# A change to a kernel

A Trainium2 kernel in raw Bass. Each change is traced through the code before it is run; then its result is given, and at the end why.

## The inputs

From the reference program:

~~~python
D_MODEL = 1024
BATCH = 1
SEQ = 256
DEPTH = 4
DEC_BATCH = 8
DEC_SEQ = 1
PAST_LEN = 2048
PAGE_SIZE = 128
N_MIXERS = 3
D_FF = 4 * D_MODEL
RMS_EPS = 1e-6
NEG_BIG = -1e30
GDN_HEADS = 8
GDN_DK = D_MODEL // GDN_HEADS
GDN_DV = D_MODEL // GDN_HEADS
GDN_KEY = GDN_HEADS * GDN_DK
GDN_VAL = GDN_HEADS * GDN_DV
GDN_CONV_CH = 2 * GDN_KEY + GDN_VAL
GDN_IN = GDN_CONV_CH + GDN_VAL + 2 * GDN_HEADS
CONV_W = 4
GDN_CHUNK = 64
ML_HEADS = 4
ML_DV = D_MODEL // ML_HEADS
ML_DK = ML_DV // 2
ML_IN = ML_HEADS * (2 * ML_DK + ML_DV) + D_MODEL + 2 * ML_HEADS
ML_CHUNK = 64
GATE_CAP = 15.0
RW_HEAD = 64
RW_HEADS = D_MODEL // RW_HEAD
RW_DECAY_LORA = 64
RW_A_LORA = 64
RW_GATE_LORA = 160
RW_GN_EPS = 64e-5
N_GDN_LAYERS = (DEPTH + 2) // 3
N_MLSTM_LAYERS = (DEPTH + 1) // 3
N_RWKV_LAYERS = DEPTH // 3
kernel_name = "hybrid_gdn_mlstm_rwkv7_decode_step"
~~~

The reference program's inputs, by name, type and shape:

~~~text
x_prompt: float32 [1, 256, 1024]
x_sample: float32 [8, 1, 1024]
state_gdn_conv: float32 [2, 8, 3, 3072]
state_gdn_S: float32 [2, 8, 8, 128, 128]
state_mlstm_C: float32 [1, 8, 4, 128, 256]
state_mlstm_n: float32 [1, 8, 4, 128]
state_mlstm_m: float32 [1, 8, 4]
state_rwkv_shift: float32 [1, 8, 1024]
state_rwkv_S: float32 [1, 8, 16, 64, 64]
norm_mix: float32 [4, 1024]
norm_ffn: float32 [4, 1024]
norm_final: float32 [1024]
gdn_w_in: float32 [2, 1024, 4112]
gdn_conv_w: float32 [2, 3072, 4]
gdn_a_log: float32 [2, 8]
gdn_dt_bias: float32 [2, 8]
gdn_norm_w: float32 [2, 128]
gdn_w_out: float32 [2, 1024, 1024]
ml_w_in: float32 [1, 1024, 3080]
ml_b_if: float32 [1, 8]
ml_norm_w: float32 [1, 1024]
ml_w_out: float32 [1, 1024, 1024]
rw_mu: float32 [1, 6, 1024]
rw_w_rkv: float32 [1, 3, 1024, 1024]
rw_w_o: float32 [1, 1024, 1024]
rw_w0: float32 [1, 1024]
rw_w1: float32 [1, 1024, 64]
rw_w2: float32 [1, 64, 1024]
rw_a0: float32 [1, 1024]
rw_a1: float32 [1, 1024, 64]
rw_a2: float32 [1, 64, 1024]
rw_g1: float32 [1, 1024, 160]
rw_g2: float32 [1, 160, 1024]
rw_k_k: float32 [1, 1024]
rw_k_a: float32 [1, 1024]
rw_r_k: float32 [1, 16, 64]
rw_lnx_w: float32 [1, 1024]
rw_lnx_b: float32 [1, 1024]
ffn_w1: float32 [4, 1024, 4096]
ffn_w2: float32 [4, 4096, 1024]
~~~

## The kernel

This version passes the check below. Parts that the changes do not touch are left out, as marked.

~~~python
import concourse.bass as bass
from concourse import mybir
from contextlib import ExitStack
import math
F32 = mybir.dt.float32
F32R = mybir.dt.float32r
ALU = mybir.AluOpType
ACT = mybir.ActivationFunctionType
AX = mybir.AxisListType
P = 128
D = 1024
KT = D // P
SEQ = 256
NS = 8
T = SEQ + NS
C = 128
FF = 4 * D
DEPTH = 4
GH = 8
MH = 4
RH = 16
UNIT = 256
UT = UNIT // P
# ... lines 24 to 26 left out
GATE_CAP = 15.0
HD = 64
# ... lines 29 to 33 left out
RW_LN_SHIFT = 10.0 * math.log(2.0)
# ... lines 35 to 40 stand in the diff
class Counts:
    def __init__(self):
        self.waited, self.given, self.handed = {}, {}, {}
        self.tiles = self.units = self.parts = 0
    def seen(self, sem, n=1):
        self.waited[sem] = self.waited.get(sem, 0) + n
        return self.waited[sem]
    def up(self, sem, n=1):
        self.given[sem] = self.given.get(sem, 0) + n
        return n
    def own(self, sem):
        return self.given.get(sem, 0)
    def expect(self, sem, n=1):
        self.handed[sem] = self.handed.get(sem, 0) + n
        return self.handed[sem]
def flat(ap, n):
    names = "abcd"[:len(ap.shape)]
    v = ap.rearrange(" ".join(names) + " -> (" + " ".join(names) + ")")
    return v.rearrange("(r n) -> r n", n=n)
def hybrid_trunk(nc, a, o):
    ctx = ExitStack()
    with ctx:
        place = {}
        def sb(name, shape):
            place[name] = nc.sbuf_base
            return ctx.enter_context(nc.sbuf_tensor(name, shape, F32))
        x = sb("x", [P, KT, T])
        hn = sb("hn", [P, KT, T])
        acts = sb("acts", [P, 8 * KT, T])
# ... lines 70 to 75 stand in the diff
        vec1 = sb("vec1", [P, P])
# ... lines 77 to 85 stand in the diff
        rows = sb("rows", [P, 5, T + NS])
        cols = sb("cols", [P, 4, 16])
        rstd = sb("rstd", [P, 2, T])
# ... lines 89 to 100 left out
        lnc = sb("lnc", [P, 2])
        glm = sb("glm", [P, 4 * GH])
# ... lines 103 to 108 stand in the diff
        X6, Z6, M6, PX6 = (tri[:, i].rearrange("p a (b c) -> p (a b) c", b=2) for i in range(4))
# ... lines 110 to 121 left out
        RG = rows[:, 2]
# ... lines 123 to 128 left out
        def semaphore(name):
            return ctx.enter_context(nc.semaphore(name))
# ... lines 131 to 138 left out
        ms_ev = semaphore("ms_ev")
# ... lines 140 to 159 left out
        gexp_ok = semaphore("gexp_ok")
        gln_ok = semaphore("gln_ok")
# ... lines 162 to 164 left out
        rstd_ok = semaphore("rstd_ok")
# ... lines 166 to 168 left out
        mln_ok = gexp_ok
# ... lines 170 to 173 left out
        mgate_ev = semaphore("mgate_ev")
        rk_ev = semaphore("rk_ev")
# ... lines 176 to 178 left out
        gabs_ok = semaphore("gabs_ok")
        os_ok = semaphore("os_ok")
# ... lines 181 to 184 left out
        mabs_ok = gabs_ok
        mbias_ok = os_ok
# ... lines 187 to 193 left out
        ar_ok = semaphore("ar_ok")
# ... lines 195 to 197 left out
        cum_ev = semaphore("cum_ev")
        dot_ev = semaphore("dot_ev")
# ... lines 200 to 204 left out
        hn_ok = semaphore("hn_ok")
# ... lines 206 to 210 left out
        shT_ev = semaphore("shT_ev")
# ... lines 212 to 214 left out
        conv_ev = cum_ev
        g_ok = ar_ok
        gate_ev = dot_ev
# ... lines 218 to 229 left out
        nT_ev = shT_ev
# ... lines 231 to 237 left out
        lin_rdy = semaphore("lin_rdy")
        whi_ok = semaphore("whi_ok")
        wlo_ok = semaphore("wlo_ok")
        hnh_ok = semaphore("hnh_ok")
        hnl_ok = semaphore("hnl_ok")
# ... lines 243 to 245 left out
        gn2_mm = semaphore("gn2_mm")
# ... lines 247 to 257 left out
        mgate_mm = gn2_mm
# ... lines 259 to 262 left out
        gate_mm = semaphore("gate_mm")
# ... lines 264 to 267 left out
        cum_mm = semaphore("cum_mm")
# ... lines 269 to 275 left out
        rg_mm = semaphore("rg_mm")
        shT_mm = semaphore("shT_mm")
        sw_mm = semaphore("sw_mm")
        vec_T = semaphore("vec_T")
        x_T = semaphore("x_T")
        conv_T = cum_mm
# ... lines 282 to 292 left out
        nT_mm = rg_mm
# ... lines 294 to 303 left out
        gp_in = semaphore("gp_in")
        consts = semaphore("consts")
        crow_in = semaphore("crow_in")
        lm_ok = semaphore("lm_ok")
        nrow_in = semaphore("nrow_in")
# ... lines 309 to 311 left out
        vec_in = semaphore("vec_in")
        wba_in = semaphore("wba_in")
# ... lines 314 to 360 left out
        ac_step = semaphore("ac_step")
        dv_step = semaphore("dv_step")
        po_step = semaphore("po_step")
        w_in = [semaphore(f"w_in{n}") for n in range(RING)]
        def A(i, n=1):
            return acts[:, 8 * i:8 * (i + n), :]
# ... lines 367 to 381 left out
        def rowbuf(i, nrow, ncol):
            return acts[0:nrow, 8 * i:, :].rearrange("p a b -> p (a b)")[:, 0:ncol]
        swin = rowbuf(7, P, 24 * NS * 4).rearrange("p (n s j) -> p n s j", n=24, s=NS)
        trif = tri[:].rearrange("p a m c -> p (a m c)")
        ml_read = trif[:, 4 * D:4 * D + MH * (2 * P + 1)].rearrange("p (h v) -> p h v", h=MH)
        nrow = trif[0:MH * NS, 4 * D + 1100:4 * D + 1100 + P]
        msm = trif[:, 4 * D + 1300:4 * D + 1940].rearrange("p (i n) -> p i n", n=MH * NS)
# ... lines 389 to 410 left out
        early = A(2).rearrange("p a b -> p (a b)")[:, 4 * T:8 * T]
# ... lines 412 to 459 left out
        def on(name, shape, base, tiles=0):
# ... lines 461 to 464 left out
        gdn_hi = on("gdn_hi", [P, KT, T], "acts", 4 * KT)
        mlstm_hi = on("mlstm_hi", [P, KT, T], "acts", 3 * KT)
        mixer_lo = on("mixer_lo", [P, KT, T], "hn")
        MVM, krow_m, vrow_m = (nc.alloc_sbuf_tensor_at(n, [P, w], F32R, offset=place["tri"] + 4 * at)
                               for n, w, at in (("mvm", NS * 2 * P, 0), ("krow_m", P, 3520), ("vrow_m", 2 * P, 3648)))
# ... lines 470 to 478 stand in the diff
        units, made = [], {lin_rdy: 0, w_part: 0, lo_mm: 0, wlo_ok: 0}
# ... lines 480 to 528 left out
        for n, (copies, _) in enumerate(units):
# ... lines 530 to 544 left out
        def _(sp):
# ... lines 546 to 568 left out
        def _(pe):
            count = Counts()
            last_read = {}
            def mm(out, lhsT, rhs, start=True, stop=True):
                return nc.tensor.matmul(out, lhsT, rhs, start=start, stop=stop)
# ... lines 574 to 581 stand in the diff
                    last = mm(ps[b][:, 0:T], ones[:], sq[:, 0, :], True, summed == KT)
                    count.seen(sq_ok, summed)
                for k in range(summed, KT):
                    pe.wait_ge(sq_ok, count.seen(sq_ok))
                    last = mm(ps[b][:, 0:T], ones[:], sq[:, k, :], k == 0, k == KT - 1)
                last.then_inc(ms_mm, count.up(ms_mm))
                last_read[b] = ms_ev, count.expect(ms_ev)
# ... lines 589 to 605 left out
            def split_linear(hi, lo, n_cols, evac, ready, kch=1, hooks=(), banks=8):
                for u in range(n_cols // UNIT):
                    for kc in range(kch):
                        for t in range(UT):
# ... lines 610 to 623 left out
                            else:
                                last.then_inc(lin_rdy, count.up(lin_rdy))
                                done = evac(UT * u + t) if banks < 8 else evac
# ... lines 627 to 633 left out
                    if kch > 1:
# ... lines 635 to 640 stand in the diff
                        pe.wait_ge(lm_ok, count.seen(lm_ok))
# ... lines 642 to 654 left out
                    for h in range(2):
# ... lines 656 to 660 left out
                        for m in range(8 * h, 8 * h + 8):
                            at = slice((m % 8) * HD, (m % 8 + 1) * HD)
# ... lines 663 to 671 left out
                        if (l, 2 + h) in fill:
# ... lines 673 to 695 stand in the diff
                    pe.wait_ge(*last_read[b])
# ... lines 697 to 700 left out
                def cumulate_decays():
# ... lines 702 to 712 left out
                def sum_squares():
                    pe.wait_ge(l2sq_ok, count.seen(l2sq_ok))
                    b = 6
                    pe.wait_ge(*last_read[b])
                    for h in range(GH):
                        hot = ehot[:, 31 - h:63 - h]
                        mm(ps[b][64:96, 0:T], hot, A(5, 2)[:, GH + h, :], h == 0, h == GH - 1)
                        mm(ps[b][96:128, 0:T], hot, A(5, 2)[:, h, :], h == 0, h == GH - 1)
                    pe.wait_ge(kqs_ok, count.seen(kqs_ok))
                    mm(ps[b][:, T:T + GH * NS], ones[:], qk_s).then_inc(sums_mm, count.up(sums_mm))
                    last_read[b] = smp_ok, count.expect(smp_ok)
# ... lines 724 to 744 left out
                def decay_exponents():
# ... lines 746 to 766 left out
                def grams():
# ... lines 768 to 774 stand in the diff
                    pe.wait_ge(st_in, count.seen(st_in, 16))
                    b = 6
                    pe.wait_ge(*last_read[b])
                    for g in range(2):
                        cut = slice(g * P, (g + 1) * P)
# ... lines 780 to 951 left out
# ... lines 952 to 973 stand in the diff
# ... lines 974 to 979 left out
                def cumulate_forget():
# ... lines 981 to 994 left out
                def sample_gates():
# ... lines 996 to 1006 left out
                def sample_rows():
# ... lines 1008 to 1039 left out
                def outer_pair(h, q):
# ... lines 1041 to 1047 stand in the diff
                osq0, mo0 = count.waited.get(osq_ok, 0), count.waited.get(mo_ok, 0)
                def sample_norm():
# ... lines 1050 to 1052 left out
                    sq = msm[:, 14:16].rearrange("p a (b s) -> p (a b) s", s=NS).rearrange("p (h r) s -> p h r s", r=2)
# ... lines 1054 to 1419 left out
            for k in range(KT):
# ... lines 1421 to 1423 left out
                tp(ps[b][:, SEQ:T], rowbuf(3, NS, D)[:, k * P:(k + 1) * P]).then_inc(x_T, count.up(x_T))
                last_read[b] = x_upd, count.expect(x_upd)
            pe.wait_ge(vec_in, count.seen(vec_in, 16 * VEC_LOADS))
            b = 0
            pe.wait_ge(*last_read[b])
            tp(ps[b][:, 0:P], rowbuf(0, P, P))
# ... lines 1430 to 1440 stand in the diff
                for h in range(2):
# ... lines 1442 to 1448 left out
        def _(ac):
            count = Counts()
            def act(out, in_, f, bias=0.0, scale=1.0):
                return nc.scalar.activation(out, in_, f, bias=bias, scale=scale)
            def exp_ln_table():
                nc.scalar.preload_act_table_set("natural_log_exp_and_others")
            def c(i, n=P):
                return cst[0:n, i:i + 1]
            def rsqrt(out, tmp, in_, eps, scale, evac, done, exp_bias=None, power=-0.5):
                act(tmp, in_, ACT.Ln, bias=eps, scale=scale).then_inc(evac, count.up(evac))
# ... lines 1459 to 1471 stand in the diff
                if count.parts >= SPLITS:
                    used, value = parts[count.parts - SPLITS][2]
                    ac.wait_ge(used, value)
# ... lines 1475 to 1480 stand in the diff
                    act(hi[:, k, :], hn[:, k, :], ACT.Copy).then_inc(hnh_ok, count.up(hnh_ok))
            def out_projection(i):
                ac.wait_ge(lin_rdy, count.tiles + 1)
# ... lines 1484 to 1497 left out
            def mlp(i):
# ... lines 1499 to 1513 left out
                for n in range(FF // P - LEAD):
# ... lines 1515 to 1538 stand in the diff
                    if n < 16:
                        ac.wait_ge(ac_step, count.own(ac_step))
                        act(A(5, 2)[:, n, 0:SEQ], acts[:, n, 0:SEQ], ACT.Square)
                ac.wait_ge(cw_in, 16 * (j + 1))
                for n in range(32):
# ... lines 1544 to 1546 left out
                    if n < 24:
                        act(tail[:, n, :], src[:, SEQ - 3:T], ACT.Copy)
                        act(acts[:, n, 0:SEQ], src[:, 0:SEQ], ACT.Copy, scale=cw[:, n, 3:4]).then_inc(pre_ok, count.up(pre_ok))
                    else:
# ... lines 1551 to 1556 stand in the diff
                        ac.wait_ge(sconv_ok, count.seen(sconv_ok))
# ... lines 1558 to 1639 left out
                for n in range(6):
                    ac.wait_ge(tl_mm, count.seen(tl_mm))
                    act(rowbuf(5, 3 + NS, 3 * D)[:, n * 512:(n + 1) * 512], ps[TL_BANKS[n]][0:3 + NS, :], ACT.Copy).then_inc(
# ... lines 1643 to 1664 stand in the diff
                        ac.wait_ge(mkv_mm, count.seen(mkv_mm))
                        act(ml_srow, ps[6][:, 0:2 * P], ACT.Copy).then_inc(mkv_ev, count.up(mkv_ev))
                    ac.wait_ge(lin_rdy, count.tiles)
                    if n == 14:
                        ac.wait_ge(mrow_ok, count.seen(mrow_ok))
                        act(rows[0:MH, 3, SEQ:], rows[0:MH, 3, SEQ:], ACT.Exp)
                        act(rows[0:MH, 4, 0:T], rows[0:MH, 4, 0:T], ACT.Exp).then_inc(mrow_exp, count.up(mrow_exp))
                    act(acts[:, n, :], ps[(count.tiles - 1) % 4][:, 0:T], ACT.Copy if n < 16 else ACT.Sigmoid).then_inc(
# ... lines 1673 to 1678 stand in the diff
                    e = ml_e[:, h]
                    act(e[:, 1, :], ps[0][:, C:SEQ], ACT.Exp, bias=cols[:, 1, h:h + 1], scale=-1.0)
                    act(e[:, 0::2, :], e[:, 0::2, :], ACT.Exp, scale=-1.0).then_inc(mE_exp, count.up(mE_exp))
                    act(cols[:, 3, 2 * h:2 * h + 2], cols[:, 2, 2 * h:2 * h + 2], ACT.Exp).then_inc(
# ... lines 1683 to 1873 left out
            at = 0
            for w, n in ((a["norm_mix"], 32), (a["norm_ffn"], 32), (a["norm_final"], 8), (a["ml_norm_w"], 8), (a["rw_mu"], 48)):
                ac.dma_start(rowbuf(0, P, P)[at:at + n, :], flat(w, P)).then_inc(vec_in, 16)
                at += n
            at = 0
            for name, n in (("rw_w0", 8), ("rw_a0", 8), ("rw_k_k", 8), ("rw_k_a", 8), ("rw_r_k", 8), ("rw_lnx_w", 8),
                            ("rw_lnx_b", 8), ("gdn_norm_w", 2)):
# ... lines 1881 to 1892 stand in the diff
                    ac.wait_ge(y_mm, count.seen(y_mm))
                    last = act(rowbuf(1 + t, n, D)[:, h * 512:(h + 1) * 512], ps[2 * t + h][0:n, :], ACT.Copy)
                    last.then_inc(y_ev, count.up(y_ev))
        @block.vector
        def _(dv):
            count = Counts()
            def tt(out, in0, in1, op):
                return nc.vector.tensor_tensor(out, in0, in1, op)
            def ts(out, in0, s0, op0, s1=None, op1=None):
                if op1 is None:
                    return nc.vector.tensor_scalar(out, in0, s0, None, op0)
                return nc.vector.tensor_scalar(out, in0, s0, s1, op0, op1)
            def stt(out, in0, s, op0, in1, op1):
# ... lines 1906 to 1917 stand in the diff
                tt(h1[:, n % 2, :], ps[(count.tiles - 1) % 8][:, 0:T], rstd[:, 1, :], ALU.mult).then_inc(dv_step, count.up(dv_step))
                dv.wait_ge(dv_step, count.own(dv_step))
                tt(x[:, n, :], x[:, n, :], h1[:, n % 2, :], ALU.add).then_inc(x_upd, count.up(x_upd))
# ... lines 1921 to 1924 left out
            def weight_lo():
                n, t, _, space = parts[count.parts]
                count.parts += 1
                dv.wait_ge(whi_ok, count.parts)
# ... lines 1929 to 1938 stand in the diff
                        dv.wait_ge(ml_out, prompt_stores(i))
                dv.wait_ge(hnh_ok, count.seen(hnh_ok))
                stt(hn_split[:, 1, k, :], x[:, k, :], vec1[:, V_FFN + KT * i + k:V_FFN + KT * i + k + 1], ALU.mult,
                    hn_split[:, 0, k, :], ALU.subtract).then_inc(hnl_ok, count.up(hnl_ok))
# ... lines 1943 to 1995 left out
            def gdn(j):
                def conv_states():
                    for h in range(2):
                        dv.wait_ge(conv_T, count.seen(conv_T))
# ... lines 2000 to 2031 stand in the diff
                    tt(swin[:, a0:a1], swin[:, a0:a1], bc(cw[:, a0:a1], NS, 2), ALU.mult).then_inc(dv_step, count.up(dv_step))
                    dv.wait_ge(dv_step, count.own(dv_step))
                    nc.vector.tensor_reduce(acts[:, a0:a1, SEQ:T], swin[:, a0:a1], AX.X, ALU.add).then_inc(
                        sconv_ok, count.up(sconv_ok))
                dv.wait_ge(cw_in, count.seen(cw_in, 16))
                for n in range(24):
                    dv.wait_ge(pre_ok, count.seen(pre_ok))
                    src = ps[n % 4]
                    for tap in range(3):
# ... lines 2041 to 2043 left out
                        if tap < 2:
                            last.then_inc(dv_step, count.up(dv_step))
# ... lines 2046 to 2051 stand in the diff
                    if n == 11:
                        dv.wait_ge(gc_mm, count.seen(gc_mm))
                        copy(RG[0:2 * GH, 0:SEQ], ps[5][0:2 * GH, 0:SEQ]).then_inc(dv_step, count.up(dv_step))
# ... lines 2055 to 2131 left out
                def sample_gates():
# ... lines 2133 to 2184 left out
                gate_columns(3)
# ... lines 2186 to 2198 stand in the diff
                ts(r[1][:, 0:T], r[1][:, 0:T], GATE_CAP, ALU.mult).then_inc(dv_step, count.up(dv_step))
# ... lines 2200 to 2205 stand in the diff
                dv.wait_ge(mg_ok, count.own(mg_ok))
                s = slice(SEQ, T)
# ... lines 2208 to 2210 left out
                tt(r[2][:, s], r[3][:, s], r[0][:, s], ALU.max).then_inc(dv_step, count.up(dv_step))
                dv.wait_ge(dv_step, count.own(dv_step))
                tt(r[3][:, s], r[3][:, s], r[2][:, s], ALU.subtract).then_inc(dv_step, count.up(dv_step))
# ... lines 2214 to 2220 stand in the diff
                for _ in range(5):
                    weight_lo()
# ... lines 2223 to 2574 left out
            dv.wait_ge(vec_T, count.seen(vec_T))
            copy(vec1[:], ps[0][:, 0:P])
# ... lines 2577 to 2583 stand in the diff
        @block.gpsimd
        def _(po):
            count = Counts()
            gp_ = nc.gpsimd
            def load(dst, src, done):
                po.dma_start(dst, src).then_inc(done, count.up(done, 16))
# ... lines 2590 to 2601 left out
            def masks():
# ... lines 2603 to 2624 left out
                def done(ins):
                    ins.then_inc(po_step, count.up(po_step))
                    po.wait_ge(po_step, count.own(po_step))
                for g, r in enumerate(halves):
                    at = slice(g * HD, (g + 1) * HD)
# ... lines 2630 to 2707 left out
            def sum_squares(sq, n):
                po.wait_ge(sq_ok, count.seen(sq_ok))
                for k in range(1, n):
                    po.wait_ge(sq_ok, count.seen(sq_ok))
                    if k > 1:
                        po.wait_ge(po_step, count.own(po_step))
                    last = gp_.tensor_tensor(sq[:, 0, :], sq[:, 0, :], sq[:, k, :], ALU.add)
                    if k < n - 1:
                        last.then_inc(po_step, count.up(po_step))
                last.then_inc(ssq_ok, count.up(ssq_ok))
                count.seen(sq_ok, KT - n)
            def load_gdn(i):
# ... lines 2720 to 2731 stand in the diff
                if i:
                    load(st[:], a["state_gdn_S"][j].rearrange("s h k v -> k (s h) v"), st_in)
            def mlstm(j):
                po.wait_ge(mrow_ok, count.seen(mrow_ok))
                load(o["m_p"][0, 0].rearrange("(h a) -> h a", a=1), rows[0:MH, 2, 0:1], ml_out)
# ... lines 2737 to 2742 left out
                for h in range(MH):
                    load(o["n_s"][0, :, h, :], nout[h * NS:(h + 1) * NS, :], ml_out)
                load(o["n_p"][0, 0], nout[32:36, :], ml_out)
# ... lines 2746 to 2757 stand in the diff
                po.wait_ge(ss_out, state_stores(0))
                load(st[:].rearrange("p (n r) v -> p n (r v)", r=2), a["state_mlstm_C"][0].rearrange("s h k v -> k (s h) v"), st_in)
            def rwkv(j):
# ... lines 2761 to 2793 left out
                for n in range(2):
# ... lines 2795 to 2801 stand in the diff
                for s in range(NS):
                    load(rS[:, :, s, :], a["state_rwkv_S"][0, s].rearrange("(q h) v k -> (h v) q k", h=2), rS_in)
            count.seen(sq_ok, KT)
            for i in range(DEPTH):
                (load_gdn, load_mlstm, load_rwkv)[i % 3](i)
                if i == 0:
# ... lines 2808 to 2814 stand in the diff
                dst = o["y_p"][0, t * P:(t + 1) * P, :] if t < 2 else o["y_s"][:, 0, :]
                load(dst, rowbuf(1 + t, n, D), y_out)
# ... lines 2817 to 2850 left out
~~~

## The check

Each version is built for the chip and then run in the instruction-level simulator with its race detector on. The run must end, and the outputs must be finite and agree with the reference within bounds. A version can fail by a data race, a semaphore race, a deadlock, NaN or inf, wrong values, a read of memory that it has not written, or a refusal by the build. The simulator fills memory that was never written with NaN and refuses most reads of bytes that still belong to an earlier tile. The race detector takes semaphore waits and drains, with what follows from them, as order. Queue order serves between TensorE's matmuls and transposes, except in the row-tile case below; on another engine it does not order a compute instruction's write after an earlier compute instruction's read, whatever the distance. It also counts as data races, when nothing orders them, two engines on one PSUM bank and 32-partition quadrant, reads included; two matmuls from different row tiles of one tiling mode into one bank and quadrant; and two Pool instructions in which different Q7 cores both read or both write the same 16 partitions, the cores being counted from each operand's start partition. A wait on an engine's compute instruction covers its earlier compute instructions. Most reads of SBUF or PSUM bytes last written under another tensor's name are refused, padding included.

## Change 1, to the kernel above

~~~diff
--- before.py
+++ after.py
@@ -35,6 +35,7 @@
 VEC_LOADS = 13
 SPLITS = 4
 LEAD = 3
+EARLY = 2
 V_MIX, V_FFN, V_FINAL, V_ML, V_MU = 0, 32, 64, 72, 80
 V_W0, V_A0, V_KK, V_KA, V_RK, V_LNW, V_LNB, V_GN = 0, 8, 16, 24, 32, 40, 48, 56
 ONE, EPS, QSCALE, RW_SHIFT, RW_EPS, ZERO = range(6)
@@ -70,6 +71,8 @@
         ring = sb("ring", [P, RING, KT, UNIT])
         st = sb("st", [P, 64, P])
         ident = sb("ident", [P, P])
+        wba = sb("wba", [P, KT, 2 * GH])
+        wb_hi = ctx.enter_context(nc.sbuf_tensor("wb_hi", [P, P], F32R))
         ones = sb("ones", [P, P])
         upper = sb("upper", [P, P])
         negm = sb("negm", [P, P])
@@ -77,9 +80,8 @@
         vec2 = sb("vec2", [P, 58])
         pair = sb("pair", [P, P])
         cst = sb("cst", [P, 6])
-        wba = sb("wba", [P, KT, 2 * GH])
         cw = sb("cw", [P, 24, 4])
-        gp = sb("gp", [GH, 4])
+        gates_p = sb("gp", [40, 4])
         tail = sb("tail", [P, 24, 3 + NS])
         tri = sb("tri", [P, 6, 8, P])
         vk = sb("vk", [P, 2, 8, P])
@@ -103,6 +105,7 @@
         gl = sb("gl", [P, 4 * GH])
         rep = sb("rep", [P, GH + 2])
         sel4 = sb("sel4", [P, P])
+        gp = gates_p[0:GH]
         ps = [ctx.enter_context(nc.psum_tensor(f"ps{i}", [P, 512], F32)) for i in range(8)]
         AT, X, Z, QK, M, PX = (tri[:, i] for i in range(6))
         halves = (slice(0, HD), slice(HD, P))
@@ -470,9 +473,11 @@
         MVS = nc.alloc_sbuf_tensor_at("mvs", [P, 2, D], F32R, offset=place["hn"])
         krow_r, vrow_r = (nc.alloc_sbuf_tensor_at(n, [P, 2 * P], F32R, offset=place["rows"] + 4 * (T + NS) * i)
                           for i, n in enumerate(("krow_r", "vrow_r")))
+        wb_lo = nc.alloc_sbuf_tensor_at("wb_lo", [P, P], F32R, offset=place["wba"])
+        wb_raw = wba[:].rearrange("p k n -> p (k n)")
+        wb_at = wb_raw.rearrange("p (a q k h) -> p a q k h", a=2, q=2, k=4)
         hn_split = nc.alloc_sbuf_tensor_at("hn_split", [P, 2, KT, T], F32R, offset=place["tri"])
         h1_split = nc.alloc_sbuf_tensor_at("h1_split", [P, 2, FF // P, T], F32R, offset=place["acts"])
-        squares = trif[:, 0:KT * T].rearrange("p (k t) -> p k t", k=KT)
         relu = trif[:, 2 * KT * T:(2 * KT + 4) * T].rearrange("p (n t) -> p n t", n=4)
         h1 = trif[:, (2 * KT + 4) * T:(2 * KT + 6) * T].rearrange("p (n t) -> p n t", n=2)
         gdn_out = []
@@ -574,8 +579,7 @@
             def tp(out, in_):
                 n = in_.shape[0]
                 return nc.tensor.transpose(out, in_, ident[0:n, 0:n])
-            def norm(sq, summed=0):
-                b = 7
+            def norm(sq, summed=0, b=7):
                 pe.wait_ge(*last_read[b])
                 if summed:
                     pe.wait_ge(ssq_ok, count.seen(ssq_ok))
@@ -635,6 +639,15 @@
                         count.tiles += UT
                     if u in hooks:
                         hooks[u]()
+            def gate_products(hi, b, done):
+                pe.wait_ge(*last_read[b])
+                for k in range(KT):
+                    cut = slice(64 * (k // 4) + 8 * (k % 4), 64 * (k // 4) + 8 * (k % 4) + 40)
+                    out = ps[b][0:40, 0:T]
+                    mm(out, wb_hi[:, cut], hi[:, k, :], k == 0, False)
+                    mm(out, wb_hi[:, cut], mixer_lo[:, k, :], False, False)
+                    last = mm(out, wb_lo[:, cut], hi[:, k, :], False, k == KT - 1)
+                last.then_inc(done, count.up(done))
             def invert64(fill, x_, m_, z_, px_):
                 for l in range(LEVELS64):
                     for h in range(2):
@@ -673,23 +686,19 @@
                             fill[l, 2 + h]()
                 pe.wait_ge(Q_ev, count.seen(Q_ev))
             def gdn(j):
-                pe.wait_ge(crow_in, count.seen(crow_in, 16))
-                for h in range(2):
-                    b = 4 + h
-                    pe.wait_ge(*last_read[b])
-                    for n in range(12):
-                        last = tp(ps[b][:, 24 * n:24 * n + 24], rowbuf(4, 24, 3 * D)[:, (12 * h + n) * P:(12 * h + n + 1) * P])
-                    last.then_inc(conv_T, count.up(conv_T))
-                    last_read[b] = conv_ev, count.expect(conv_ev)
-                pe.wait_ge(wba_in, count.seen(wba_in, 16))
-                b = 6
-                pe.wait_ge(*last_read[b])
-                for k in range(KT):
-                    pe.wait_ge(hn_ok, count.seen(hn_ok))
-                    mm(ps[b][0:GH, 0:T], wba[:, k, GH:2 * GH], hn[:, k, :], k == 0, k == KT - 1)
-                    last = mm(ps[b][32:32 + GH, 0:T], wba[:, k, 0:GH], hn[:, k, :], k == 0, k == KT - 1)
-                last.then_inc(gate_mm, count.up(gate_mm))
-                last_read[b] = gate_ev, count.expect(gate_ev)
+                count.seen(hnl_ok)
+                def gates():
+                    gate_products(gdn_hi, 6, gate_mm)
+                    last_read[6] = gate_ev, count.expect(gate_ev)
+                def conv_states():
+                    pe.wait_ge(crow_in, count.seen(crow_in, 16))
+                    for h in range(2):
+                        b = 4 + h
+                        pe.wait_ge(*last_read[b])
+                        for n in range(12):
+                            last = tp(ps[b][:, 24 * n:24 * n + 24], rowbuf(4, 24, 3 * D)[:, (12 * h + n) * P:(12 * h + n + 1) * P])
+                        last.then_inc(conv_T, count.up(conv_T))
+                        last_read[b] = conv_ev, count.expect(conv_ev)
                 def log_decays_to_columns():
                     pe.wait_ge(g_ok, count.seen(g_ok))
                     b = 4
@@ -768,7 +777,7 @@
                     gram(2, 0)
                     gram(3, 1)
                 split_linear(gdn_hi, mixer_lo, 4 * D, lambda n: taps_ok if n < 24 else gdn_ev, hnl_ok, banks=4,
-                             hooks={3: log_decays_to_columns, 5: cumulate_decays, 11: sum_squares, 13: decay_exponents,
+                             hooks={0.5: gates, 0: conv_states, 3: log_decays_to_columns, 5: cumulate_decays, 11: sum_squares, 13: decay_exponents,
                                     14: query_exponents, 15: grams})
                 def sample_products():
                     pe.wait_ge(smp_ok, count.seen(smp_ok))
@@ -952,22 +961,16 @@
                 pe.wait_ge(o_ok, count.seen(o_ok, 4))
                 linear(lambda k: A(4)[:, k, :], D, x_upd, None)
             def mlstm(j):
-                pe.wait_ge(wba_in, count.seen(wba_in, 16))
-                for g in range(2):
-                    b = g
-                    pe.wait_ge(*last_read[b])
-                    for k in range(KT):
-                        if g == 0:
-                            pe.wait_ge(hn_ok, count.seen(hn_ok))
-                        last = mm(ps[b][0:MH, 0:T], wba[:, k, MH * g:MH * (g + 1)], hn[:, k, :], k == 0, k == KT - 1)
-                    last.then_inc(mgate_mm, count.up(mgate_mm))
-                last_read[0] = mgate_ev, count.expect(mgate_ev)
-                last_read[1] = mgate_ev, count.expect(mgate_ev, 0)
-                pe.wait_ge(nrow_in, count.seen(nrow_in, 64))
-                b = 2
-                pe.wait_ge(*last_read[b])
-                tp(ps[b][:, 0:MH * NS], nrow).then_inc(nT_mm, count.up(nT_mm))
-                last_read[b] = nT_ev, count.expect(nT_ev)
+                count.seen(hnl_ok)
+                def gates():
+                    gate_products(mlstm_hi, 4, mgate_mm)
+                    last_read[4] = mgate_ev, count.expect(mgate_ev)
+                def sample_normalisers():
+                    pe.wait_ge(nrow_in, count.seen(nrow_in, 64))
+                    b = 6
+                    pe.wait_ge(*last_read[b])
+                    tp(ps[b][:, 0:MH * NS], nrow).then_inc(nT_mm, count.up(nT_mm))
+                    last_read[b] = nT_ev, count.expect(nT_ev)
                 def gates_to_columns():
                     pe.wait_ge(mg_ok, count.seen(mg_ok))
                     b = 5
@@ -1041,7 +1044,7 @@
                     outer_products(h, q, 4 + q)
                     outer_products(h, q + 1, 5 + q)
                 split_linear(mlstm_hi, mixer_lo, 3 * D, lambda n: ml_ev, hnl_ok, banks=4,
-                             hooks={3: gates_to_columns, 5: cumulate_forget, 8.5: sample_gates, 8: sample_rows,
+                             hooks={0.5: gates, 0: sample_normalisers, 3: gates_to_columns, 5: cumulate_forget, 8.5: sample_gates, 8: sample_rows,
                                     9.5: sample_columns, 9: lambda: outer_pair(0, 0), 10.5: lambda: outer_pair(0, 2),
                                     10: lambda: outer_pair(1, 0), 11.5: lambda: outer_pair(1, 2)})
                 made_by = {}
@@ -1430,11 +1433,11 @@
             tp(ps[b][:, P:P + 58], rowbuf(6, 58, P)).then_inc(vec_T, count.up(vec_T))
             last_read[b] = vec_ok, count.expect(vec_ok)
             for i in range(DEPTH):
-                norm(squares if i else A(7), KT - 2)
+                norm(hn if i else A(7), KT - 2, 1)
                 (gdn, mlstm, rwkv)[i % 3](i // 3)
                 split_linear(hn_split[:, 0], hn_split[:, 1], FF, relu_ev, hnl_ok, hooks={1: lambda: norm(A(7), KT)})
                 split_linear(h1_split[:, 0], h1_split[:, 1], D, x_upd, h1_ok, kch=4)
-            norm(squares, KT - 2)
+            norm(hn, KT - 2, 1)
             pe.wait_ge(hn_ok, count.seen(hn_ok, KT))
             for t in range(3):
                 n = P if t < 2 else NS
@@ -1459,13 +1462,21 @@
                 ac.wait_ge(evac, count.own(evac))
                 act(out, tmp, ACT.Exp, bias=exp_bias if exp_bias is not None else 0.0, scale=power).then_inc(
                     done, count.up(done))
-            def norm(sq):
+            def norm(sq, i, early=0):
+                if early:
+                    gate_weights_hi()
                 for k in range(KT):
+                    if early and k == KT - 1:
+                        ac.wait_ge(lin_rdy, count.tiles)
+                        weight_hi()
                     ac.wait_ge(x_upd, count.seen(x_upd))
                     act(sq[:, k, :], x[:, k, :], ACT.Square).then_inc(sq_ok, count.up(sq_ok))
-                exp_ln_table()
+                for _ in range(1, early):
+                    weight_hi()
+                if not i:
+                    exp_ln_table()
                 ac.wait_ge(ms_mm, count.seen(ms_mm))
-                rsqrt(rstd[:, 1, :], rstd[:, 0, :], ps[7][:, 0:T], c(EPS), 1.0 / D, ms_ev, rstd_ok)
+                rsqrt(rstd[:, 1, :], rstd[:, 0, :], ps[1][:, 0:T], c(EPS), 1.0 / D, ms_ev, rstd_ok)
             def weight_hi():
                 n, t, _, space = parts[count.parts]
                 ac.wait_ge(w_in[n % RING], 16 * wloads[n])
@@ -1475,6 +1486,9 @@
                 act(space[:, count.parts % SPLITS, 0], ring[:, n % RING, :, t * P:(t + 1) * P],
                     ACT.Copy).then_inc(whi_ok, count.up(whi_ok))
                 count.parts += 1
+            def gate_weights_hi():
+                ac.wait_ge(wba_in, count.seen(wba_in, 64))
+                act(wb_hi[:], wb_raw, ACT.Copy).then_inc(hnh_ok, count.up(hnh_ok))
             def mixer_hi(hi):
                 for k in range(KT):
                     ac.wait_ge(hn_ok, count.seen(hn_ok))
@@ -1515,24 +1529,24 @@
                     weight_hi()
                 count.tiles += KT
             def gdn(j):
-                first = LEAD if j else 1
-                for _ in range(first):
+                if not j:
                     weight_hi()
-                ac.wait_ge(gate_mm, count.seen(gate_mm))
+                    gate_weights_hi()
                 mixer_hi(gdn_hi)
-                for _ in range(LEAD - first):
+                for _ in range(LEAD - (EARLY if j else 1)):
                     weight_hi()
-                ac.wait_ge(gp_in, count.seen(gp_in, 32))
-                act(gp[:, 2:3], gp[:, 0:1], ACT.Exp)
-                ac.wait_ge(gabs_ok, count.seen(gabs_ok))
-                gates = (slice(0, GH), slice(32, 32 + GH))
-                for r in gates:
-                    last = act(rows[r, 0, 0:T], rows[r, 1, 0:T], ACT.Exp, scale=-1.0)
-                last.then_inc(ac_step, count.up(ac_step))
-                ac.wait_ge(ac_step, count.own(ac_step))
-                for r in gates:
-                    last = act(rows[r, 0, 0:T], rows[r, 0, 0:T], ACT.Ln, bias=cst[r, ONE:ONE + 1])
-                last.then_inc(gln_ok, count.up(gln_ok))
+                def gate_logs():
+                    ac.wait_ge(gp_in, count.seen(gp_in, 32))
+                    act(gp[:, 2:3], gp[:, 0:1], ACT.Exp)
+                    ac.wait_ge(gabs_ok, count.seen(gabs_ok))
+                    gates = (slice(0, GH), slice(32, 32 + GH))
+                    for r in gates:
+                        last = act(rows[r, 0, 0:T], rows[r, 1, 0:T], ACT.Exp, scale=-1.0)
+                    last.then_inc(ac_step, count.up(ac_step))
+                    ac.wait_ge(ac_step, count.own(ac_step))
+                    for r in gates:
+                        last = act(rows[r, 0, 0:T], rows[r, 0, 0:T], ACT.Ln, bias=cst[r, ONE:ONE + 1])
+                    last.then_inc(gln_ok, count.up(gln_ok))
                 def silu_tile(n):
                     ac.wait_ge(taps_ok, count.seen(taps_ok))
                     act(acts[:, n, 0:SEQ], acts[:, n, 0:SEQ], ACT.Silu).then_inc(ac_step, count.up(ac_step))
@@ -1551,6 +1565,8 @@
                         act(acts[:, n, :], src[:, 0:T], ACT.Copy).then_inc(gdn_ev, count.up(gdn_ev))
                     if n < 32 - LEAD:
                         weight_hi()
+                    if n == 1:
+                        gate_logs()
                     if 2 <= n < 26:
                         silu_tile(n - 2)
                     if n == 19:
@@ -1643,22 +1659,25 @@
                         tl_ev, count.up(tl_ev))
                 out_projection(3 * j)
             def mlstm(j):
-                for _ in range(LEAD):
+                mixer_hi(mlstm_hi)
+                for _ in range(LEAD - EARLY):
                     weight_hi()
-                ac.wait_ge(mgate_mm, count.seen(mgate_mm, 2))
-                mixer_hi(mlstm_hi)
-                nc.scalar.preload_act_table_set("exp_and_others")
                 count.seen(gp_in, 32)
-                ac.wait_ge(mbias_ok, count.seen(mbias_ok))
-                act(rows[0:MH, 0, 0:T], ps[0][0:MH, 0:T], ACT.Tanh, bias=gp[0:MH, 2:3], scale=1.0 / GATE_CAP)
-                act(rows[0:MH, 1, 0:T], ps[1][0:MH, 0:T], ACT.Tanh, bias=gp[0:MH, 3:4], scale=1.0 / GATE_CAP).then_inc(
-                    mgate_ev, count.up(mgate_ev))
-                ac.wait_ge(mabs_ok, count.seen(mabs_ok))
-                exp_ln_table()
-                act(rows[0:MH, 2, 0:T], rows[0:MH, 2, 0:T], ACT.Exp, scale=-1.0).then_inc(ac_step, count.up(ac_step))
-                ac.wait_ge(ac_step, count.own(ac_step))
-                act(rows[0:MH, 2, 0:T], rows[0:MH, 2, 0:T], ACT.Ln, bias=c(ONE, MH)).then_inc(
-                    mln_ok, count.up(mln_ok))
+                def gate_caps():
+                    nc.scalar.preload_act_table_set("exp_and_others")
+                    ac.wait_ge(mbias_ok, count.seen(mbias_ok))
+                    ac.wait_ge(mgate_mm, count.seen(mgate_mm))
+                    for g in range(2):
+                        r = slice(32 * g, 32 * g + MH)
+                        last = act(rows[0:MH, g, 0:T], ps[4][r, 0:T], ACT.Tanh, bias=gates_p[r, 2 + g:3 + g], scale=1.0 / GATE_CAP)
+                    last.then_inc(mgate_ev, count.up(mgate_ev))
+                def gate_logs():
+                    exp_ln_table()
+                    ac.wait_ge(mabs_ok, count.seen(mabs_ok))
+                    act(rows[0:MH, 2, 0:T], rows[0:MH, 2, 0:T], ACT.Exp, scale=-1.0).then_inc(ac_step, count.up(ac_step))
+                    ac.wait_ge(ac_step, count.own(ac_step))
+                    act(rows[0:MH, 2, 0:T], rows[0:MH, 2, 0:T], ACT.Ln, bias=c(ONE, MH)).then_inc(
+                        mln_ok, count.up(mln_ok))
                 for n in range(24):
                     count.tiles += 1
                     if n == 18:
@@ -1673,6 +1692,10 @@
                         ml_ev, count.up(ml_ev))
                     if n < 24 - LEAD:
                         weight_hi()
+                    if n == 1:
+                        gate_caps()
+                    if n == 2:
+                        gate_logs()
                 exp_ln_table()
                 def weights_of(h):
                     ac.wait_ge(mE_ok, count.seen(mE_ok))
@@ -1881,12 +1904,12 @@
                 ac.dma_start(rowbuf(6, 58, P)[at:at + n, :], flat(a[name], P)).then_inc(vec_in, 16)
                 at += n
             for i in range(DEPTH):
-                norm(squares if i else A(7))
+                norm(hn if i else A(7), i, (0, EARLY, 0, EARLY)[i])
                 if i % 3 == 2:
                     count.seen(hn_ok, KT)
                 (gdn, mlstm, rwkv)[i % 3](i // 3)
                 mlp(i)
-            norm(squares)
+            norm(hn, DEPTH)
             for t in range(3):
                 n = P if t < 2 else NS
                 for h in range(2):
@@ -1906,12 +1929,20 @@
                 return nc.vector.scalar_tensor_tensor(out=out, in0=in0, scalar=s, in1=in1, op0=op0, op1=op1)
             def copy(out, in_):
                 return nc.vector.tensor_copy(out, in_)
-            def norm(g):
+            def norm(g, hi=None, first=False):
                 dv.wait_ge(rstd_ok, count.seen(rstd_ok))
                 dv.wait_ge(x_upd, count.own(x_upd))
                 for k in range(KT):
+                    if hi is not None and k > 1:
+                        mixer_lo_tile(hi, k - 2)
                     stt(hn[:, k, :], x[:, k, :], vec1[:, g + k:g + k + 1], ALU.mult, rstd[:, 1, :], ALU.mult).then_inc(
                         hn_ok, count.up(hn_ok))
+                    if first and k == 1:
+                        weight_lo()
+                        gate_weights_lo()
+                if hi is not None:
+                    mixer_lo_tile(hi, KT - 2)
+                    mixer_lo_tile(hi, KT - 1)
             def scaled_residual_tile(n):
                 count.tiles += 1
                 dv.wait_ge(lin_rdy, count.tiles)
@@ -1929,10 +1960,12 @@
                 hi, lo = (space[:, (count.parts - 1) % SPLITS, i] for i in range(2))
                 tt(lo, ring[:, n % RING, :, t * P:(t + 1) * P], hi, ALU.subtract).then_inc(
                     wlo_ok, count.up(wlo_ok))
-            def mixer_lo_part(hi):
-                for k in range(KT):
-                    dv.wait_ge(hnh_ok, count.seen(hnh_ok))
-                    tt(mixer_lo[:, k, :], hn[:, k, :], hi[:, k, :], ALU.subtract).then_inc(hnl_ok, count.up(hnl_ok))
+            def gate_weights_lo():
+                dv.wait_ge(hnh_ok, count.seen(hnh_ok))
+                tt(wb_lo[:], wb_raw, wb_hi[:], ALU.subtract).then_inc(hnl_ok, count.up(hnl_ok))
+            def mixer_lo_tile(hi, k):
+                dv.wait_ge(hnh_ok, count.seen(hnh_ok))
+                tt(mixer_lo[:, k, :], hn[:, k, :], hi[:, k, :], ALU.subtract).then_inc(hnl_ok, count.up(hnl_ok))
             def split_lo(i, k):
                 if k == 0:
                     if i % 3 == 1:
@@ -2000,32 +2033,26 @@
                         copy(swin[:, 12 * h:12 * h + 12, :, 0:3],
                              ps[4 + h][:, 0:288].rearrange("p (n b j) -> p n b j", b=NS, j=3)).then_inc(
                                  conv_ev, count.up(conv_ev))
-                first = LEAD if j else 1
-                if j:
-                    conv_states()
-                for _ in range(first):
+                for _ in range(LEAD - (EARLY if j else 1)):
                     weight_lo()
-                dv.wait_ge(gate_mm, count.seen(gate_mm))
-                mixer_lo_part(gdn_hi)
-                for _ in range(LEAD - first):
-                    weight_lo()
-                if not j:
-                    conv_states()
-                dv.wait_ge(gp_in, count.seen(gp_in, 32))
                 ga, gb = slice(0, GH), slice(32, 32 + GH)
-                ts(rows[ga, 3, 0:T], ps[6][ga, 0:T], gp[:, 1:2], ALU.add)
-                ts(rows[gb, 3, 0:T], ps[6][gb, 0:T], -1.0, ALU.mult).then_inc(gate_ev, count.up(gate_ev))
-                dv.wait_ge(gate_ev, count.own(gate_ev))
-                for r in (ga, gb):
-                    last = stt(rows[r, 1, 0:T], rows[r, 3, 0:T], -1.0, ALU.mult, rows[r, 3, 0:T], ALU.max)
-                last.then_inc(gabs_ok, count.up(gabs_ok))
-                dv.wait_ge(gln_ok, count.seen(gln_ok))
-                for r in (ga, gb):
-                    last = stt(rows[r, 3, 0:T], rows[r, 3, 0:T], 0.0, ALU.max, rows[r, 0, 0:T], ALU.add)
-                last.then_inc(dv_step, count.up(dv_step))
-                dv.wait_ge(dv_step, count.own(dv_step))
-                ts(RG[ga, 0:T], rows[ga, 3, 0:T], gp[:, 2:3], ALU.mult, -1.0, ALU.mult)
-                ts(RG[gb, 0:T], rows[gb, 3, 0:T], -1.0, ALU.mult).then_inc(g_ok, count.up(g_ok))
+                def gates():
+                    dv.wait_ge(gp_in, count.seen(gp_in, 32))
+                    dv.wait_ge(gate_mm, count.seen(gate_mm))
+                    ts(rows[ga, 3, 0:T], ps[6][ga, 0:T], gp[:, 1:2], ALU.add)
+                    ts(rows[gb, 3, 0:T], ps[6][gb, 0:T], -1.0, ALU.mult).then_inc(gate_ev, count.up(gate_ev))
+                    dv.wait_ge(gate_ev, count.own(gate_ev))
+                    for r in (ga, gb):
+                        last = stt(rows[r, 1, 0:T], rows[r, 3, 0:T], -1.0, ALU.mult, rows[r, 3, 0:T], ALU.max)
+                    last.then_inc(gabs_ok, count.up(gabs_ok))
+                def log_decays():
+                    dv.wait_ge(gln_ok, count.seen(gln_ok))
+                    for r in (ga, gb):
+                        last = stt(rows[r, 3, 0:T], rows[r, 3, 0:T], 0.0, ALU.max, rows[r, 0, 0:T], ALU.add)
+                    last.then_inc(dv_step, count.up(dv_step))
+                    dv.wait_ge(dv_step, count.own(dv_step))
+                    ts(RG[ga, 0:T], rows[ga, 3, 0:T], gp[:, 2:3], ALU.mult, -1.0, ALU.mult)
+                    ts(RG[gb, 0:T], rows[gb, 3, 0:T], -1.0, ALU.mult).then_inc(g_ok, count.up(g_ok))
                 def sample_conv(a0, a1):
                     copy(swin[:, a0:a1, :, 3], tail[:, a0:a1, 3:]).then_inc(dv_step, count.up(dv_step))
                     dv.wait_ge(dv_step, count.own(dv_step))
@@ -2046,6 +2073,12 @@
                             dv.wait_ge(dv_step, count.own(dv_step))
                     last.then_inc(taps_ok, count.up(taps_ok))
                     weight_lo()
+                    if n == 0:
+                        gates()
+                    if n == 2:
+                        log_decays()
+                    if n == 4:
+                        conv_states()
                     if n == 7:
                         dv.wait_ge(gT_mm, count.seen(gT_mm))
                         copy(gcol[:, :, GH:2 * GH], ps[4][:, 0:16].rearrange("p (a n) -> p a n", a=2)).then_inc(gT_ev, count.up(gT_ev))
@@ -2186,13 +2219,17 @@
                 residual(3 * j)
             def mlstm(j):
                 dv.wait_ge(gp_in, count.seen(gp_in, 32))
-                ts(gp[0:MH, 2:4], gp[0:MH, 0:2], 1.0 / GATE_CAP, ALU.mult).then_inc(mbias_ok, count.up(mbias_ok))
-                for _ in range(LEAD):
+                for g in range(2):
+                    r = slice(32 * g, 32 * g + MH)
+                    last = ts(gates_p[r, 2 + g:3 + g], gates_p[r, g:g + 1], 1.0 / GATE_CAP, ALU.mult)
+                last.then_inc(mbias_ok, count.up(mbias_ok))
+                for _ in range(LEAD - EARLY):
                     weight_lo()
-                mixer_lo_part(mlstm_hi)
+                nc.vector.memset(trif[:, 2112:3136], 0.0)
+                weight_lo()
                 dv.wait_ge(nT_mm, count.seen(nT_mm))
-                copy(msm[:, 11], ps[2][:, 0:MH * NS]).then_inc(nT_ev, count.up(nT_ev))
-                nc.vector.memset(trif[:, 2112:3136], 0.0)
+                copy(msm[:, 11], ps[6][:, 0:MH * NS]).then_inc(nT_ev, count.up(nT_ev))
+                weight_lo()
                 r = [rows[0:MH, n, :] for n in range(5)]
                 dv.wait_ge(mgate_ev, count.seen(mgate_ev))
                 ts(r[0][:, 0:T], r[0][:, 0:T], GATE_CAP, ALU.mult)
@@ -2200,6 +2237,7 @@
                 dv.wait_ge(dv_step, count.own(dv_step))
                 stt(r[2][:, 0:T], r[1][:, 0:T], -1.0, ALU.mult, r[1][:, 0:T], ALU.max).then_inc(
                     mabs_ok, count.up(mabs_ok))
+                weight_lo()
                 dv.wait_ge(mln_ok, count.seen(mln_ok))
                 stt(r[1][:, 0:T], r[1][:, 0:T], 0.0, ALU.min, r[2][:, 0:T], ALU.subtract).then_inc(
                     mg_ok, count.up(mg_ok))
@@ -2214,7 +2252,7 @@
                 dv.wait_ge(dv_step, count.own(dv_step))
                 tt(r[3][:, T:T + NS], r[0][:, s], r[2][:, s], ALU.subtract)
                 ts(r[4][:, s], r[2][:, s], -1.0, ALU.mult)
-                for _ in range(6):
+                for _ in range(3):
                     weight_lo()
                 dv.wait_ge(mT_mm, count.seen(mT_mm))
                 copy(cols[:, 0, :], ps[5][:, 0:16]).then_inc(mT_ev, count.up(mT_ev))
@@ -2577,7 +2615,11 @@
             copy(vec2[:], ps[0][:, P:P + 58]).then_inc(vec_ok, count.up(vec_ok))
             dv.wait_ge(vec_ok, count.own(vec_ok))
             for i in range(DEPTH):
-                norm(V_MIX + KT * i)
+                if i % 2:
+                    for _ in range(EARLY):
+                        weight_lo()
+                    gate_weights_lo()
+                norm(V_MIX + KT * i, (gdn_hi, mlstm_hi, None)[i % 3], i == 0)
                 (gdn, mlstm, rwkv)[i % 3](i // 3)
                 mlp(i)
             norm(V_FINAL)
@@ -2720,12 +2762,15 @@
                 j = i // 3
                 if i:
                     po.wait_ge(x_upd, 16 * i)
-                load(wba[:], a["gdn_w_in"][j][:, 4 * D:].rearrange("(k p) n -> p k n", p=P), wba_in)
+                for q in range(2):
+                    for n in range(2):
+                        load(wb_at[:, n, q], a["gdn_w_in"][j][4 * P * n:4 * P * (n + 1), 4 * D + GH * (1 - q):4 * D + GH * (2 - q)].rearrange(
+                            "(k p) n -> p k n", p=P), wba_in)
                 load(gp[:, 0:1], a["gdn_a_log"][j].rearrange("(h a) -> h a", a=1), gp_in)
                 load(gp[:, 1:2], a["gdn_dt_bias"][j].rearrange("(h a) -> h a", a=1), gp_in)
                 load(cw[:], a["gdn_conv_w"][j].rearrange("(n p) t -> p n t", p=P), cw_in)
                 if i:
-                    sum_squares(squares, KT - 2)
+                    sum_squares(hn, KT - 2)
                     po.wait_ge(x_upd, 16 * i + KT)
                     po.wait_ge(ss_out, state_stores(i - 1))
                 load(rowbuf(4, 24, 3 * D), a["state_gdn_conv"][j].rearrange("b t c -> (b t) c"), crow_in)
@@ -2746,12 +2791,15 @@
                 load(o["C_p"][0, 0].rearrange("h k v -> k h v"), ml_read[:, :, 0:2 * P], ml_out)
             def load_mlstm(i):
                 po.wait_ge(x_upd, 16 * i)
-                load(wba[:, :, 0:2 * MH], a["ml_w_in"][0][:, 3 * D:].rearrange("(k p) n -> p k n", p=P), wba_in)
+                for q in range(2):
+                    for n in range(2):
+                        load(wb_at[:, n, q, :, 0:MH], a["ml_w_in"][0][4 * P * n:4 * P * (n + 1), 3 * D + MH * q:3 * D + MH * (q + 1)].rearrange(
+                            "(k p) n -> p k n", p=P), wba_in)
                 for n in range(2):
-                    load(gp[0:MH, n:n + 1], a["ml_b_if"][0, n * MH:(n + 1) * MH].rearrange("(h a) -> h a", a=1), gp_in)
+                    load(gates_p[32 * n:32 * n + MH, n:n + 1], a["ml_b_if"][0, n * MH:(n + 1) * MH].rearrange("(h a) -> h a", a=1), gp_in)
                 for s in range(NS):
                     load(m0row[:, s:s + 1], a["state_mlstm_m"][0, s].rearrange("(h a) -> h a", a=1), m0_in)
-                sum_squares(squares, KT - 2)
+                sum_squares(hn, KT - 2)
                 po.wait_ge(x_upd, 16 * i + KT)
                 for h in range(MH):
                     load(nrow[h * NS:(h + 1) * NS, :], a["state_mlstm_n"][0, :, h, :], nrow_in)
@@ -2795,7 +2843,7 @@
                     po.wait_ge(s2T_ev, count.seen(s2T_ev, 1 if n else NP + 1))
                     load(o["rS_p"][0, 0, 8 * n:8 * n + 8].rearrange("(q h) v k -> (h v) q k", h=2), s2o, rp_out)
             def load_rwkv(i):
-                sum_squares(squares, KT - 2)
+                sum_squares(hn, KT - 2)
                 po.wait_ge(x_upd, 16 * i + KT)
                 load(shin, a["state_rwkv_shift"][0], shin_in)
                 po.wait_ge(sts_out, 16 * MH)
@@ -2808,7 +2856,7 @@
                     masks()
                 (gdn, mlstm, rwkv)[i % 3](i // 3)
                 sum_squares(A(7), KT)
-            sum_squares(squares, KT - 2)
+            sum_squares(hn, KT - 2)
             for t in range(3):
                 n = P if t < 2 else NS
                 po.wait_ge(y_ev, count.seen(y_ev, 2))
~~~

### Trace

1. The hunks, in order.
- `EARLY = 2` is added.
- `wba` moves up and F32R `wb_hi` [P,P] is added; `gp` becomes a view of `gates_p` [40,4].
- `wb_lo` (F32R, [P,P]) is placed at `place["wba"]`. `wb_raw` and `wb_at` are views of `wba`. `squares` goes.
- PE: `norm` takes a bank. `gate_products` is new (40 output partitions). The gates, conv transposes and normaliser transpose become hooks 0.5 and 0; the mLSTM gates use bank 4 and the normalisers bank 6. Mixer norms use bank 1 and, after layer 0, `hn` as scratch.
- ACT: `norm` gets early weight splits, `gate_weights_hi` is new, and the gate logs and caps move into the tile loops.
- DVE: `norm` interleaves `mixer_lo_tile`, `gate_weights_lo` is new, and gates, log decays, conv states and `weight_lo` calls move.
- Pool: gate weights load in four pieces (`wba_in` 64), the mLSTM biases go to partitions 0 and 32, and sums run over `hn`.

2. Layout of the gate weights. `wba` is 8*16 = 128 floats per partition. In `wb_at` the column is 64a + 32q + 8k + h. For k=0 the `cut` is 0:40: columns 0..7 are (a0,q0,k0) and 32..39 are (a0,q1,k0). For k=3 it is 24:64, giving 24..31 and 56..63. For k=7 it is 88:128, giving 88..95 and 120..127. Output rows 0..7 therefore hold q=0 and rows 32..39 hold q=1. GDN loads q=0 from `4*D + GH`, the alpha columns, which matches the old use of `GH:2*GH` for rows 0..7. The products are the right ones, and rows 8..31 are never consumed in the printed lines.

3. Is the accumulation legal? The first matmul has start at k=0, covers 40 partitions (two quadrants) and is the only group open in that bank at that point. The Trainium skill's PSUM page says start clears the bank on the written quadrants. All 24 matmuls share one region, so this closes.

4. Counts on `hnh_ok` and `hnl_ok`. In layer 0 ACT runs `weight_hi`, `gate_weights_hi` (+1), then eight `mixer_hi` tiles. DVE writes hn 0 and hn 1, runs `weight_lo`, `gate_weights_lo` (sees 1), then the tiles. PE adds one with `count.seen(hnl_ok)`, so the tile waits start at the second increment and also cover the first. In layer 1 ACT increments the gate copy before the weights; DVE waits for two weights, then the gate copy. ACT's second early weight follows the last square, which needs `x_upd` from the residual, already issued on DVE. No cycle shows.

5. Number of `weight_lo` calls in the mLSTM. Before: 3 + 6 = 9 ahead of `mT_mm`. After: 2 early, 1, 1, 1, 1, then 3 = 9. The totals agree. For `nT_mm`, DVE has issued four parts before it waits. PE needs parts 0 and 1 for unit 0 and then runs hook 0, so the transpose is reached. Hook 0.5 precedes it in the same way as the printed keys 8.5 and 9.5; its dispatch is in left-out lines.

6. Gate caps. PE increments `mgate_mm` once and ACT waits once. ACT reads `ps[4][0:4]` and `ps[4][32:36]`, with bias from `gates_p` on the matching partitions 0..3 and 32..35. Pool loads the biases on those partitions and DVE scales them into the columns that ACT reads, before `mbias_ok`. `last_read[4]` waits on `mgate_ev`, incremented by the second Tanh. This closes.

7. `hn` as square scratch: ACT squares tiles, Pool folds tiles 0..5, PE reads 0, 6 and 7, and DVE overwrites `hn` only after `rstd_ok`, which follows `ms_mm`. In DVE `norm`, `mixer_lo_tile(hi, k - 2)` waits on `hnh_ok` for that tile, so the subtraction reads `hn` under its own name before renaming it. The bytes are written afresh under `hn` by the next norm's squares. Good.

8. Who writes `wba` before each `act(wb_hi[:], wb_raw, ACT.Copy)`? In layer 0 the four loads each fill [P,4,8], so all 128 columns are written under `wba`; ACT waits for 64. Then `tt(wb_lo[:], wb_raw, wb_hi[:], ALU.subtract)` writes all 128 columns under `wb_lo`, at the same address. From there all 512 bytes per partition belong to `wb_lo`.

9. Layer 1: the loads go to `wb_at[:, n, q, :, 0:MH]` with MH = 4. For n=0, q=0 they write columns 0..3, 8..11, 16..19, 24..27; the last piece writes 96..99 up to 120..123. That is 4 pieces * 16 = 64 columns. Columns 4..7, 12..15, ... 124..127, the other 64, are not written under `wba` by any printed line after step 8.

10. Does the layer-1 copy touch them? `gate_weights_hi` reads `wb_raw`, the full 128 columns, after 64 more on `wba_in`. That read takes columns 4..7, last written as `wb_lo`. The values are finite layer-0 remainders and would land in output rows 4..31 and 36..39, never used. The check, however, refuses such a read of bytes last written under another tensor's name, padding included. DVE's `gate_weights_lo` reads the same full view afterwards. The old code read only `wba[:, k, MH * g:MH * (g + 1)]`, and had no alias over `wba`.

11. Can an order save it? The layer-1 load waits for `x_upd` 16, behind the layer-0 gates, so the `wb_lo` write always comes before it, and no memset or full load of `wba` appears between. Layer 3 loads all 128 columns and would be clean. The fault is confined to layer 1 but is met on every schedule.

12. Weighing: counts, banks and the packed layout hold in the printed lines; the ring hand-over and hook dispatch lie partly in left-out lines and show no fault. The certain item is the full-width read of `wba` in the mLSTM layer, half of whose columns belong to `wb_lo`. The forecast is a refused read of bytes that hold another tensor's data.

Verdict before the run: it reads memory that it has not written, or goes out of bounds (chance of passing: 9 in 100).

### Result

The version failed with a data race.

~~~text
RaceCondition: Single-core race (core 0)
WRITE(gdn_hi_52) without proper synchronization with prior op WRITE(acts) that updates crow_in to 16, but this WRITE only waited on crow_in >= 0. The prior op is SDMA packets on SWDGE queue 0 (qPoolDynamic) engines 0,1,2,3,4,5,6,7,8,9,10,11 (#7 on engine 0).
Prior Instruction I-21459 :  PL DMACopy out=[dt.float32@acts_set+8448:[[16896, 24], [1, 3072]]] in=[dt.float32@in_state_gdn_conv_dram_set:[[3072, 24], [1, 3072]]] queue=qPoolDynamic mode=Copy oob_is_err=True cce_op=AluOpType.bypass single_packet=False ant_dge_precooked=False  update:S[crow_in]+=16
Current Instruction I-15303 : ACT Activation wait:S[hn_ok]>=1 out=[dt.float32r@gdn_hi_52_set:[[2112, 128], [1, 264]]] in=[dt.float32@hn_set:[[2112, 128], [1, 264]], 0, 1, 0] func=ActivationFunctionType.Copy  update:S[hnh_ok]++1
~~~

## Trying a fix

The message pairs the Pool load of `rowbuf(4, 24, 3 * D)`, which raises `crow_in` to 16, with ACT's write of `gdn_hi_52`, which waited only for `hn_ok` >= 1. The load fills 3072 floats per partition on 24 partitions from acts tile 32; `gdn_hi` takes 2112 floats from that tile. Formerly PE transposed those rows before the gate products and ACT waited for `gate_mm`. The change drops that wait and moves the transposes to hook 0, which itself needs `gdn_hi`, so a wait alone would deadlock. The transposes must come first and reach ACT's order. With DVE's `conv_states` between `rstd_ok` and the first `hn` tile, `hn_ok` carries that order, and `swin` may replace the layer-0 squares. Step 10 also holds: layer 1's full-width read needs `wba` rewritten, hence the memset.

~~~diff
--- before.py
+++ after.py
@@ -700,4 +700,5 @@
                         last.then_inc(conv_T, count.up(conv_T))
                         last_read[b] = conv_ev, count.expect(conv_ev)
+                conv_states()
                 def log_decays_to_columns():
                     pe.wait_ge(g_ok, count.seen(g_ok))
@@ -778,5 +779,5 @@
                     gram(3, 1)
                 split_linear(gdn_hi, mixer_lo, 4 * D, lambda n: taps_ok if n < 24 else gdn_ev, hnl_ok, banks=4,
-                             hooks={0.5: gates, 0: conv_states, 3: log_decays_to_columns, 5: cumulate_decays, 11: sum_squares, 13: decay_exponents,
+                             hooks={0.5: gates, 3: log_decays_to_columns, 5: cumulate_decays, 11: sum_squares, 13: decay_exponents,
                                     14: query_exponents, 15: grams})
                 def sample_products():
@@ -1933,4 +1934,6 @@
                 dv.wait_ge(rstd_ok, count.seen(rstd_ok))
                 dv.wait_ge(x_upd, count.own(x_upd))
+                if hi is gdn_hi:
+                    conv_states()
                 for k in range(KT):
                     if hi is not None and k > 1:
@@ -2027,11 +2030,11 @@
                             fill[l, 2 + h]()
                 count.seen(P_mm, 2 * (LEVELS64 - 1))
+            def conv_states():
+                for h in range(2):
+                    dv.wait_ge(conv_T, count.seen(conv_T))
+                    copy(swin[:, 12 * h:12 * h + 12, :, 0:3],
+                         ps[4 + h][:, 0:288].rearrange("p (n b j) -> p n b j", b=NS, j=3)).then_inc(
+                             conv_ev, count.up(conv_ev))
             def gdn(j):
-                def conv_states():
-                    for h in range(2):
-                        dv.wait_ge(conv_T, count.seen(conv_T))
-                        copy(swin[:, 12 * h:12 * h + 12, :, 0:3],
-                             ps[4 + h][:, 0:288].rearrange("p (n b j) -> p n b j", b=NS, j=3)).then_inc(
-                                 conv_ev, count.up(conv_ev))
                 for _ in range(LEAD - (EARLY if j else 1)):
                     weight_lo()
@@ -2078,6 +2081,4 @@
                     if n == 2:
                         log_decays()
-                    if n == 4:
-                        conv_states()
                     if n == 7:
                         dv.wait_ge(gT_mm, count.seen(gT_mm))
@@ -2792,4 +2793,6 @@
             def load_mlstm(i):
                 po.wait_ge(x_upd, 16 * i)
+                gp_.memset(wba[:], 0.0).then_inc(po_step, count.up(po_step))
+                po.wait_ge(po_step, count.own(po_step))
                 for q in range(2):
                     for n in range(2):
~~~

Every `gdn_hi` write now follows the DVE wait for both conversions of the rows, through `hn_ok`; PE reaches them without any `hn` tile, so no cycle forms. Counts on `conv_T` and `conv_ev` are unchanged. The memset follows `x_upd` 16 and ends before the loads, so the full `wba` view belongs to its own name in layer 1. The remaining risk is a further fault of the moved hooks or early weights that the first stop hid, likely in left-out lines. Chance of passing: 66 in 100.

The patched version failed with a data race.

~~~text
RaceCondition: Single-core race (core 0)
WRITE(hn) without proper synchronization with prior op READ(hn) which is PE instruction #5760, but this WRITE is only synchronized with PE instructions through #5759.
Prior Instruction I-7014 :  PE Matmult wait:S[x_upd]>=33 out=[dt.float32@ps0_set:[[512, 9], [1, 128]]] in=[dt.float32@ident_set:[[128, 128], [1, 128]], dt.float32@hn_set+255:[[2112, 128], [1, 9]]] start_tensor_calc=True stop_tensor_calc=True is_transpose=True tile_size=(128, 32) tile_position=(0, 0) 
[cut]
~~~

### A second try, on top of the first

The first fault is gone, and another that it hid now shows in layer 2. The message is cut before the current instruction. It sets a write of `hn` against a PE transpose of `hn` from column 255, #5760, and the write follows PE only through #5759. The transpose's `x_upd` >= 33 is bank 0 after tile 0 of layer 1's second MLP product: 8 + 16 + 8 + 1. The writer is likely the norm on DVE, ordered through `ms_mm`. PE used to call `count.seen(hn_ok)` eight times in `gdn` and in `mlstm`; the change deletes these with the old products. Its count enters layer 2 at 0 while DVE has given 16, so the wait in the left-out RWKV lines likely passes at once. The last printed wait would fall 24 short. Each mixer needs `KT` restored. ACT's dropped `gate_mm` count is restored too, since left-out names may share it.

~~~diff
--- before.py
+++ after.py
@@ -688,4 +688,5 @@
             def gdn(j):
                 count.seen(hnl_ok)
+                count.seen(hn_ok, KT)
                 def gates():
                     gate_products(gdn_hi, 6, gate_mm)
@@ -964,4 +965,5 @@
             def mlstm(j):
                 count.seen(hnl_ok)
+                count.seen(hn_ok, KT)
                 def gates():
                     gate_products(mlstm_hi, 4, mgate_mm)
@@ -1534,4 +1536,5 @@
                     weight_hi()
                     gate_weights_hi()
+                count.seen(gate_mm)
                 mixer_hi(gdn_hi)
                 for _ in range(LEAD - (EARLY if j else 1)):
~~~

With 16 counted before layer 2, PE's next `hn_ok` wait asks for 24, all eight tiles that DVE writes there, and the final wait asks for 8 * 5 = 40, all of which DVE gives. The bare counts add no wait, so they cannot close a cycle by themselves. The rest of the RWKV layer, layer 3 and the outputs have not been proved by the run; a semaphore that a left-out name shares is the main risk. Chance of passing: 77 in 100.

The patched version passed the check.

The check passes, which bears out both causes. It does not prove the `wba` memset or the bare `gate_mm` count, which no run tried alone; the latter guesses at left-out lines, as does the RWKV wait. This cures both faults; the patched version was not run on a chip. It gives up the GDN layer's hook 0 and the `n == 4` place, and in the GDN layers the `hn` tiles now wait for the rows. "The transposes must come first" is too strong: free staging clear of `gdn_hi` would also serve. "A wait alone would deadlock" holds for a wait on the transposes only; a wait of ACT on `crow_in` would not deadlock, but would let `gdn_hi` overwrite the rows before their transposes. The bare counts add no wait, yet they raise the values of later waits, so that they close no cycle is shown by the run and not by their being bare. Other printed places to mend: none seen.

## Why change 1 failed

The deciding rule is the check's: a compute instruction's write must be ordered after every earlier access of its bytes, by waits or drains and what follows from them, or between TensorE's matmuls and transposes by their queue, except two matmuls from different row tiles of one tiling mode into one bank and quadrant. The Trainium skill's DMA page agrees that only the full completion count shows landed data. ACT's wait on the gate products used to give that chain. For the second fault, a wait for at least a count protects only if that count includes earlier layers' increments; otherwise those alone satisfy it. On a chip, rows loaded early are overwritten before their transposes, and a late load corrupts `gdn_hi`.

The trace in hindsight. No step compared the two placements. Step 1 lists the conv transposes as moved, but nothing lists what ACT's wait ahead of `mixer_hi(gdn_hi)` had protected. Step 4 follows only `hnh_ok` and `hnl_ok`, so it misses that PE stopped counting `hn_ok` in the gated layers; the second run met that in layer 2.

Steps 8 to 11 describe the full `wb_raw` read in layer 1 over columns last written as `wb_lo`. By the check's rule it stands, and the patched version clears `wba` first. No run met it: the first stopped in layer 0, and the later ones already had the memset. Steps 11 and 12 were wrong to expect it to decide the run. Step 12's "counts, banks and the packed layout hold" was wrong as to the counts.

To carry over. When a change removes a wait or moves a reader later, list every buffer that the wait protected, compare the byte ranges of staging loads with tensors placed over the same memory, here `rowbuf(4, ...)` and `gdn_hi`, and carry forward the count that the removed wait had kept.
